# A change to a kernel

A Trainium2 kernel in raw Bass. Each change is traced through the code before it is run; then its result is given, and at the end why.

## The inputs

From the reference program:

~~~python
D_MODEL = 1024
BATCH = 1
SEQ = 256
DEPTH = 1
D_MIX = D_MODEL
GLA_HEADS = 4
GLA_DV = (D_MIX // 2) // GLA_HEADS
GLA_DK = GLA_DV // 2
GLA_LOWRANK = 16
GLA_TAU = 16.0
GLA_CHUNK = 16
ATT_HEADS = 8
ATT_HD = (D_MIX - GLA_HEADS * GLA_DV) // ATT_HEADS
DILATIONS = ((128, 1), (512, 4), (2048, 16))
ATT_BLOCK = 128
N_GROUPS = 4
EXPERTS_PER_GROUP = 8
N_EXPERTS = N_GROUPS * EXPERTS_PER_GROUP
TOP_K = 2
D_FF_EXPERT = 512
MOE_BLOCK = 128
EPS = 1e-6
GLA_QK = GLA_HEADS * GLA_DK
GLA_V = GLA_HEADS * GLA_DV
ATT_W = ATT_HEADS * ATT_HD
IN_SIZES = (GLA_QK, GLA_QK, GLA_V, GLA_V, GLA_LOWRANK, ATT_W, ATT_W, ATT_W)
IN_SPLITS = tuple(sum(IN_SIZES[:i + 1]) for i in range(len(IN_SIZES) - 1))
IN_COLS = sum(IN_SIZES)
CTX_LEN = 256
GRID_W = 64
CHUNK = 64
HG_DK = 128
HG_HEADS = D_MODEL // HG_DK
HG_DV = D_MODEL // HG_HEADS
HG_FDIM = HG_HEADS * HG_DK
HG_VDIM = HG_HEADS * HG_DV
ML_HEADS = 4
ML_DV = D_MODEL // ML_HEADS
ML_DK = ML_DV // 2
ML_QKDIM = ML_HEADS * ML_DK
def setup_inputs(seed=0):
    out = dict(first_inputs(seed))
    for name, value in second_inputs(seed + 1).items():
        if name != "x":
            out[name + "_2"] = value
    return out
def setup_inputs(seed=0):
    import zlib
    import numpy as np
    out = dict(_drawn_inputs(seed))
    spreads = {}
    factors = {'router_group_b': 6.566,
     'router_expert_b': 3.429,
     'ctx_2': 2.771,
     'b_ada_2': 2.693,
     'norm1_g_2': 8.0,
     'norm2_g_2': 11.787,
     'hg_lb_logits_2': 6.852,
     'hg_norm_g_2': 8.0,
     'ml_conv_b_2': 64.0,
     'ml_norm_g_2': 44.694,
     'b_group_2': 20.003,
     'b_router_2': 46.504,
     'final_norm_g_2': 7.995,
     'ml_conv_w_2': 6.702}
    for name, (base, spread) in spreads.items():
        noise = np.random.default_rng([zlib.crc32(name.encode()), seed]).standard_normal(out[name].shape)
        drawn = base * np.exp(spread * noise) if base else spread * noise
        out[name] = jnp.asarray(drawn.astype(out[name].dtype))
    for name, factor in factors.items():
        out[name] = (out[name] * factor).astype(out[name].dtype)
    return out
~~~

## The kernel

This version passes the check below. Parts that the changes do not touch are left out, as marked.

~~~python
from contextlib import ExitStack, contextmanager
import concourse.bass as bass
from concourse import mybir
ALU = mybir.AluOpType
ACT = mybir.ActivationFunctionType
AX_X = mybir.AxisListType.X
F32 = mybir.dt.float32
I32 = mybir.dt.int32
U8 = mybir.dt.uint8
P = 128
D = 1024
T = 256
TT = T // P
KD = D // P
# ... lines 15 to 23 left out
NE, NG, EPG = 32, 4, 8
FF = 512
KF = FF // P
SLOTS = 32
MAXBLK = 2 * T // SLOTS + NE
class Chain:
    def __init__(self, sem):
        self.sem, self.n = sem, 0
# ... lines 32 to 38 left out
def phase(nc, tag):
    sems = []
    with ExitStack() as st:
        def sb(name, shape, dt=F32):
            return st.enter_context(nc.sbuf_tensor(tag + name, shape, dt))
        def sem(name):
            sems.append(nc.alloc_semaphore(tag + name))
            return sems[-1]
        yield st, sb, sem
    nc.clear_and_free_semaphores(sems)
    nc.all_engine_barrier()
def setup(nc, stack):
# ... lines 51 to 54 left out
    c.ring = sb("weight_ring", [P, 6, KD * FF])
    c.h = sb("residual", [P, TT, D])
    c.ident = sb("ident", [P, P])
    c.ones = sb("ones", [P, P])
    c.neg_half = sb("neg_half", [P, 16])
# ... lines 60 to 70 left out
    c.ps = stack.enter_context(nc.psum_tensor("ps", [P, 8, BANK], F32))
    c.vch = Chain(stack.enter_context(nc.semaphore("vector_steps")))
# ... lines 73 to 102 left out
def piece(c, slot, n=FF, k=KD):
    return c.ring[:, slot, 0:k * n].rearrange("p (k n) -> p k n", k=k)
def load_one(c, sp, sems, u, which, W, e=None, third=None):
    e = bass.ds(u, 1) if e is None else e
    slot = 3 * u + which
    if which == 2:
        src = W[2][0, e].rearrange("o (p k) f -> p o (k f)", k=KF)
    else:
        src = W[which][0, e].rearrange("o (p k) f -> p o (k f)", k=KD)
    dst = c.ring[:, slot, :] if u < 2 else third[:, which, :]
    sp.dma_start(dst.rearrange("p (o n) -> p o n", o=1), src).then_inc(sems[slot], 16)
def load_cols(c, sp, sems, slot, w, a):
    sp.dma_start(piece(c, slot), w[0, :, a:a + 512].rearrange("(k p) n -> p k n", p=P)).then_inc(sems[slot], 16)
def row_view(ap, a, b, parts=P):
    return ap[0:1, a:b].to_broadcast([parts, b - a])
PT_GROUPS = [(it, jt, half) for it in range(TT) for jt in range(it + 1) for half in range(2)]
def mixer1(c, t, mod):
    nc, ps, h = c.nc, c.ps, c.h
    with phase(nc, "m1_") as (st, sb, sem):
# ... lines 122 to 128 left out
        stat = sb("stat", [P, 2, 16])
# ... lines 130 to 148 left out
        add = sb("add", [P, TT, T])
# ... lines 150 to 173 left out
        s_sq, s_stat, s_rstd, s_n = sem("squares"), sem("stat"), sem("rstd"), sem("normed")
# ... lines 175 to 209 left out
        def _(sp):
# ... lines 211 to 223 left out
            W = [t[x] for x in ("expert_w1", "expert_w3", "expert_w2")]
            for x in read_order[NX - 6:]:
                sp.wait_ge(*read(x))
                load_one(c, sp, c.s_e1, slots[x] // 3, slots[x] % 3, W)
        @block.gpsimd
        def _(pool):
            link = lambda ins: c.pch(pool, ins)
            pool.memset(c.neg_half[:], -0.5).then_inc(s_zero, 1)
# ... lines 232 to 238 left out
            pool.memset(c.ones[:], 1.0).then_inc(s_iota, 1)
            pool.wait_ge(s_stat, 1)
            pool.wait_ge(s_zero, 1)
            pool.tensor_tensor(stat[:, 1, 0:TT], stat[:, 0, 0:TT], c.neg_half[:, 0:TT], ALU.pow).then_inc(s_rstd, 1)
# ... lines 243 to 245 left out
            pool.dma_start(gn[:], row_view(t["gla_norm_g"], 0, GDV)).then_inc(s_gn, 16)
# ... lines 247 to 251 left out
            pool.tensor_tensor(stat[:, 1, 0:8], stat[:, 0, 0:8], c.neg_half[:, 0:8], ALU.pow).then_inc(s_orstd, 1)
        @block.tensor
        def _(pe):
# ... lines 255 to 287 left out
            def scores(it, heads, bank):
                w = (it + 1) * P
                for a in heads:
                    r = slice((a % 2) * 64, (a % 2) * 64 + 64)
# ... lines 292 to 295 left out
            def p_transposes(g):
                it, jt, half = PT_GROUPS[g]
# ... lines 298 to 302 left out
                for q in range(4):
                    last = pe.transpose(ps[:, g % 4, q * P:(q + 1) * P], src[:, half * 4 + q, jt * P:(jt + 1) * P], c.ident[:])
# ... lines 305 to 319 left out
            def level(l):
# ... lines 321 to 327 left out
                for hh in range(2):
                    for tile in range(TT if l < NLV else 1):
                        for par in range(2):
                            r = slice(par * 64, par * 64 + 64)
# ... lines 332 to 341 left out
            def mod_total(i):
                pe.wait_ge(s_mptk, i + 1)
                for q in range(4):
                    last = pe.matmul(ps[:, 6, (4 * i + q) * 2:(4 * i + q) * 2 + 2], mpart[:, i % 2, q * P:(q + 1) * P], pick[:],
                                     start=False, stop=(i == NP_ - 1 and q == 3), skip_group_check=True)
                last.then_inc(s_msum, 1)
            def mod_piece(i):
                pe.wait_ge(*has_come(ADA + i))
                if i == 0:
# ... lines 351 to 353 left out
                    pe.matmul(ps[:, 6, 0:2 * NC], brow[:], each[:].rearrange("p k r -> p (k r)"), start=True, stop=False, skip_group_check=True)
# ... lines 355 to 414 left out
            def merge(tt, half, ks):
                for k in ks:
                    last = pe.matmul(ps[:, 4 + 2 * half + tt, :], nT[:, k, tt * P:(tt + 1) * P], piece(c, slots[WO + half])[:, k, :],
                                     start=(k == 4), stop=(k == 3))
                return last
            for half in range(2):
                pe.wait_ge(*has_come(WO + half))
# ... lines 422 to 433 left out
            for tt in range(TT):
                pe.wait_ge(s_cT, tt + 1)
                for half in range(2):
                    merge(tt, half, range(4)).then_inc(s_mix, 1)
        @block.scalar
        def _(act):
# ... lines 440 to 446 left out
            act.activation(junk, h[:, 1, :], ACT.Square, accum_out=stat[:, 0, 1:2]).then_inc(s_sq, 1)
            act.wait_ge(s_rstd, 1)
            act.activation(n[:, 1, :], h[:, 1, :], ACT.Copy, scale=stat[:, 1, 1:2]).then_inc(s_n, 1)
# ... lines 450 to 503 left out
            for g, (it, jt, half) in enumerate(PT_GROUPS):
                act.wait_ge(s_PT, g + 1)
                hs = slice(half * 4, half * 4 + 4)
# ... lines 507 to 546 left out
        def _(dve):
# ... lines 548 to 550 left out
            dve.tensor_tensor_reduce(sq[:], h[:, 0, :], h[:, 0, :], 1.0, 0.0, ALU.mult, ALU.add, stat[:, 0, 0:1]).then_inc(s_sq, 1)
            dve.wait_ge(s_sq, 2)
            dve.tensor_scalar(stat[:, 0, 0:TT], stat[:, 0, 0:TT], 1.0 / D, EPS, ALU.mult, ALU.add).then_inc(s_stat, 1)
            dve.wait_ge(s_rstd, 1)
            dve.tensor_scalar(n[:, 0, :], h[:, 0, :], stat[:, 1, 0:1], None, ALU.mult).then_inc(s_n, 1)
# ... lines 556 to 591 left out
            def take_s1(half):
                dve.wait_ge(s_S, half + 2)
                for par in range(2):
                    a = 4 * half + par
                    ins = dve.tensor_tensor(S1[:, a:a + 3:2, :], ps[:, (2, 0)[half] + par, :].rearrange("p (q n) -> p q n", q=2),
# ... lines 597 to 622 left out
            for i in range(2):
                link(dve.tensor_tensor_scan(G[:, i, :], c.ones[:, 0:1].to_broadcast([P, T]), zT[:, i, :],
# ... lines 625 to 658 left out
            for i2 in range(TT):
# ... lines 660 to 662 left out
                link(dve.tensor_reduce(stat[:, 0, i2 * 4:i2 * 4 + 4], sq[:, 0:512].rearrange("p (a n) -> p a n", a=4), AX_X, ALU.add))
            dve.tensor_scalar(stat[:, 0, 0:8], stat[:, 0, 0:8], 1.0 / GDV, EPS, ALU.mult, ALU.add).then_inc(s_ostat, 1)
            dve.wait_ge(s_orstd, 1)
            dve.wait_ge(s_gn, 16)
            for i2 in range(TT):
                o = n[:, i2, 0:512].rearrange("p (a n) -> p a n", a=4)
                link(dve.tensor_tensor(o, o, stat[:, 1, i2 * 4:i2 * 4 + 4][:, :, None].to_broadcast([P, 4, P]), ALU.mult))
                link(dve.tensor_tensor(o, o, gn[:, None, :].to_broadcast([P, 4, P]), ALU.mult))
                dve.tensor_tensor(n[:, i2, 0:512], n[:, i2, 0:512], gr[:, i2, :], ALU.mult).then_inc(s_cat, 1)
            for tt in range(TT):
                for half in range(2):
                    dve.wait_ge(s_mix, 2 * tt + half + 1)
                    link(dve.tensor_tensor(h[:, tt, half * 512:half * 512 + 512], h[:, tt, half * 512:half * 512 + 512],
                                           ps[:, 4 + 2 * half + tt, :], ALU.add))
O_HQ, O_HF, O_HV, O_HG = 0, 1024, 3072, 4096
O_MQ, O_MV, O_MI, O_MG, O_P11, O_P12 = 5120, 6144, 7168, 7184, 8208, 9232
def context(c, t, sb, sem, nT, sq, wide):
    ps = c.ps
# ... lines 681 to 706 left out
    half = sb("ctx_w", [P, 2, KD * 256])
# ... lines 708 to 724 left out
    stat = sb("ctx_stat", [P, 2, TT])
# ... lines 726 to 735 left out
    s_sq, s_rs, s_gm, s_xn = sem("ctx_squares"), sem("ctx_rstd"), sem("ctx_gain"), sem("ctx_normed")
# ... lines 737 to 741 left out
    def sp_group(sp, g):
        a = cols[g]
        sp.dma_start(half[:, g % 2, :].rearrange("p (k n) -> p k n", k=KD),
# ... lines 745 to 760 left out
    def pool_start(pool):
        pool.wait_ge(c.s_small, SMALL)
        pool.tensor_scalar(mcol[:, 1, :], c.modc[:, 1, KD:2 * KD], 1.0, None, ALU.add).then_inc(s_gm, 1)
        pool.wait_ge(s_gm, 1)
        pool.tensor_tensor(mcol[:, 0, :], c.gain2[:, 0, :], mcol[:, 1, :], ALU.mult).then_inc(s_gm, 1)
        pool.wait_ge(s_sq, 2)
        pool.tensor_scalar(stat[:, 0, :], stat[:, 0, :], 1.0 / D, EPS, ALU.mult, ALU.add).then_inc(s_rs, 1)
        pool.wait_ge(s_rs, 1)
        pool.tensor_tensor(stat[:, 1, :], stat[:, 0, :], c.neg_half[:, 0:TT], ALU.pow).then_inc(s_rs, 1)
    def act_squares(act):
        act.wait_ge(s_x, 16)
        for tt in range(TT):
            act.activation(wideF, xc[:, tt, :], ACT.Square, accum_out=stat[:, 0, tt:tt + 1]).then_inc(s_sq, 1)
            if tt == 0:
                act.wait_ge(s_sq, 1)
    def act_scale(act):
        act.wait_ge(s_rs, 2)
        for tt in range(TT):
            act.activation(xc[:, tt, :], xc[:, tt, :], ACT.Copy, scale=stat[:, 1, tt:tt + 1]).then_inc(s_xn, 1)
# ... lines 780 to 786 left out
    def act_rows(act):
        act.wait_ge(s_gm, 2)
# ... lines 789 to 858 left out
    def pe_main(pe, i):
# ... lines 860 to 863 left out
        w = half[:, g % 2, :].rearrange("p (k n) -> p k n", k=KD)
# ... lines 865 to 867 left out
        for j in range(2):
# ... lines 869 to 874 left out
            if kind in ("mv", "hv"):
                mm = pe.matmul(o, c.ones[0:1, :], brow[:, g % 2, :], start=False, stop=True)
# ... lines 877 to 931 left out
        link = lambda ins: c.vch(dve, ins)
        link(dve.memset(Vm[:, :, MDV:VW], 1.0))
        dve.memset(Xc, 0.0).then_inc(s_pad, 1)
    def dve_step(dve, i):
        link = lambda ins: c.vch(dve, ins)
# ... lines 937 to 946 left out
        if i == 2:
            dve.wait_ge(s_ln, 1)
            link(dve.tensor_tensor(LF, LF, az, ALU.subtract))
            one = c.ones[0:MH, 0:1].to_broadcast([MH, T])
# ... lines 951 to 982 left out
        if i in at_step and groups[at_step[i]][0] in ("mk", "hf"):
# ... lines 984 to 997 left out
            else:
# ... lines 999 to 1002 left out
                for j in range(2):
# ... lines 1004 to 1006 left out
                    link(dve.tensor_tensor_scan(fs, fs, c.ones[:, 0:1].to_broadcast([P, T]), 1.0, ALU.mult, ALU.mult))
# ... lines 1008 to 1016 left out
def moe(c, t, w, last):
    nc, ps, h = c.nc, c.ps, c.h
    with phase(nc, w["tag"]) as (st, sb, sem):
        NR = NG + NE
        STATIC = NE - 2
        SETS = w["sets"]
        TURNS = STATIC // SETS
        mod = w.get("mod")
        gain, shift = c.egain, c.eshift
        if mod is not None:
# ... lines 1027 to 1031 left out
        stat = sb("stat", [P, 2, 4])
# ... lines 1033 to 1035 left out
        rb = sb("rb", [P, NR])
        gl = sb("group_logits", [P, TT, NG])
        el = sb("expert_logits", [P, TT, NE])
        tri = sb("tri", [P, P])
# ... lines 1040 to 1045 left out
        ghot = sb("ghot", [P, TT, NG])
        gtmp = sb("gtmp", [P, TT, NG])
# ... lines 1048 to 1050 left out
        both = sb("both", [P, TT, NE])
# ... lines 1052 to 1057 left out
        nblk = sb("nblk", [P, NE])
        nblk_i = sb("nblk_i", [P, NE], I32)
        cum = sb("cum", [P, NE])
        base = sb("base", [P, NE])
        cmp = sb("cmp", [1, MAXBLK - NE, NE])
        eid = sb("eid", [1, MAXBLK - NE])
        eid_i = sb("eid_i", [1, MAXBLK], I32)
        npair = sb("npair", [1, 1])
        npair_i = sb("npair_i", [1, 1], I32)
        wide = sb("wide", [P, 8, P])
        srow = sb("srow", [P, 2, T])
        wrow = sb("wrow", [P, 2, T])
        sp_ = sb("slot_of_partition", [P, 1])
        Gt = sb("Gt", [P, TT, SLOTS])
        Gtmp = sb("Gtmp", [P, TT, SLOTS])
        GwT = sb("GwT", [P, T])
        Gw2 = sb("Gw2", [P, T])
        xg = sb("xg", [P, KD, SLOTS])
        xT = sb("xT", [P, KD, SLOTS])
        act_g = sb("act_g", [P, P])
        g = sb("g", [P, KF, 32])
        gT = sb("gT", [P, KF, 32])
# ... lines 1080 to 1086 stand in the diff
        s_hot, s_pos, s_slot, s_rows, s_rtk = (sem(x) for x in ("hot", "pos_done", "slots", "rows_done", "rows_taken"))
        parts = sq[:, 0:T]
        s_table, s_pad, s_part, s_ptk = sem("block_table"), sem("router_padded"), sem("logit_parts"), sem("parts_taken")
        sems = w["sems"]
        s_w1, s_w3, s_w2 = (sems[x::3] for x in range(3))
        s_half = [sem(f"second_half_in{j}") for j in range(4)]
        third = sb("third_set", [P, 3, KD * FF]) if SETS == 3 else None
        s_up, s_gather, s_comb, s_xm, s_down = (sem(x) for x in (
            "up_done", "gather_done", "combine_done", "x_scaled", "down_done"))
        s_silu, s_xg, s_y = sem("silu_done"), sem("x_transposed"), sem("y_taken")
        s_g, s_gT, s_Gt, s_xT, s_Gw = (sem(x) for x in ("g_ready", "gT_ready", "Gt_ready", "xT_ready", "Gw_ready"))
        s_vo = sem("vector_order")
        s_sum, s_end = sem("end_squares"), sem("end_rows")
        s_out = sem("out_done")
        VO = 5 if x is None else 6
        W = [t[w[x]] for x in ("w1", "w3", "w2")]
        acc = lambda tt, a, b: ps[:, a:b, tt * 256:(tt + 1) * 256]
        def count(eng):
            eng.wait_ge(s_table, 1)
            return eng.value_load(npair_i[0:1, 0:1], min_val=1, max_val=(MAXBLK - STATIC) // 2)
        block = st.enter_context(nc.Block())
        @block.sync
# ... lines 1109 to 1126 stand in the diff
                    sp.dma_start(gate_m[32 * m:32 * m + 32, :], row_view(mod, at, at + 256, 32)).then_inc(s_gm, 16)
            for which in w["late"]:
                load_one(c, sp, sems, 1, which, W)
# ... lines 1130 to 1137 stand in the diff
                sp.wait_ge(s_up, done)
                for half in range(2):
                    cs = slice(half * KD * FF // 2, (half + 1) * KD * FF // 2)
                    for which in range(2):
                        sp.dma_start(c.ring[:, 3 * u + which, cs].rearrange("p (o n) -> p o n", o=1),
                                     W[which][0, e].rearrange("o (p k) f -> p o (k f)", k=KD)[:, :, cs]).then_inc((sems[3 * u + which], s_half[2 * u + which])[half], 16)
                sp.wait_ge(s_down, done)
                load_one(c, sp, sems, u, 2, W, e)
            pairs = count(sp)
            er = sp.alloc_register(w["tag"] + "expert")
            def expert_of(i):
                sp.load(er, eid_i[0:1, bass.ds(i, 1)])
                return bass.ds(sp.snap(er), 1)
            with sp.Fori(0, pairs) as q:
                for u in range(2):
                    load_last(u, expert_of(2 * q + (STATIC + u)), 2 * q + (STATIC + u - 1))
            if last:
                o = t["out"].rearrange("b (t p) d -> p (b t) d", p=P)
                for tt in range(TT):
                    sp.wait_ge(s_end, tt + 1)
                    sp.dma_start(o[:, tt, :], n[:, tt, :]).then_inc(s_out, 16)
                sp.wait_ge(s_out, 16 * TT)
            else:
                sp.wait_ge(s_up, 2 * pairs + STATIC)
                for p in (0, 1, 3):
                    m2_load(c, sp, t, p)
                sp.wait_ge(s_down, 2 * pairs + STATIC)
                m2_load(c, sp, t, 2)
        @block.gpsimd
        def _(pool):
# ... lines 1168 to 1181 stand in the diff
            pool.tensor_tensor(stat[:, 1, 0:TT], stat[:, 0, 0:TT], c.neg_half[:, 0:TT], ALU.pow).then_inc(s_rstd, 1)
        @block.tensor
        def _(pe):
            pe.wait_ge(s_n, 2)
            for b in range(4):
                for q in range(4):
# ... lines 1188 to 1194 stand in the diff
                    pe.wait_ge((s_nTa, s_nTd)[(k // 2) % 2], k // 4 + 1)
                j = k % 2
                mm = pe.matmul(ps[RW * j:RW * j + RW, 4, 0:T], rw[:, k, :], nT[:, k, :], start=(k < 2), stop=(k >= KD - 2))
            mm.then_inc(s_part, 1)
            pe.wait_ge(s_g, 1)
            for tt in range(TT):
                mm = pe.matmul(ps[:, 5, tt * RW:(tt + 1) * RW], parts[:, tt * P:(tt + 1) * P], halves, start=True, stop=True)
            mm.then_inc(s_lg, 1)
            def residual():
                for m in range(4):
                    mm = pe.matmul(ps[:, m, :].rearrange("p (t n) -> p t n", t=TT), c.ident[:], h[:, :, m * 256:(m + 1) * 256],
                              start=True, stop=False, skip_group_check=True)
                mm.then_inc(s_comb, 1)
            if x is not None:
# ... lines 1209 to 1219 stand in the diff
                        mm = pe.matmul(ps[32 * j:32 * j + 32, 5, 0:256], Gt[:, tt, :], n[:, tt, j * 256:(j + 1) * 256],
                                       start=(tt == 0), stop=(tt == TT - 1))
                mm.then_inc(s_gather, 1)
            def combine():
                for tt in range(TT):
                    for m in range(4):
                        r = slice(32 * m, 32 * m + 32)
                        mm = pe.matmul(ps[:, m, tt * 256:(tt + 1) * 256], GwT[r, tt * P:(tt + 1) * P], y[r, :],
                                       start=False, stop=False, skip_group_check=True)
                mm.then_inc(s_comb, 1)
            pe.wait_ge(s_Gt, 1)
            gather()
            def expert(i, q, u):
                here = c.ring[:, 3 * u:3 * u + 3, :] if u < 2 else third[:]
                w13 = here[:, 0:2, :].rearrange("p w (k f) -> p w k f", k=KD)
                w2 = here[:, 2, :].rearrange("p (k f) -> p k f", k=KF)
                known = isinstance(i, int)
                pe.wait_ge(s_xT, i + 1)
                pe.wait_ge(s_g, i + 1)
                for k in range(KD):
# ... lines 1240 to 1245 stand in the diff
                            pe.wait_ge(s_w3[u], 16 * q + (16 * TURNS + 16))
                        else:
                            pe.wait_ge(s_half[2 * u], 16 * q + 16)
                            pe.wait_ge(s_half[2 * u + 1], 16 * q + 16)
                    for j in range(4):
# ... lines 1251 to 1256 stand in the diff
                    if x is not None:
                        x.pe_taken(pe)
                    residual()
                elif x is not None and known:
                    x.pe_early(pe, i)
                pe.wait_ge(s_Gt, i + 2)
                pe.wait_ge(s_y, i + 1)
                gather()
                if not first:
                    pe.wait_ge(s_Gw, i + 1)
                    combine()
                    if x is not None and known and not second:
                        x.pe_main(pe, i)
                pe.wait_ge(s_gT, i + 1)
                pe.wait_ge(s_xg, i + 2)
                pe.wait_ge(s_w2[u], 16 * q + 16 if known else 16 * q + (16 * TURNS + 16))
                for j in range(KF):
                    for m in range(4):
                        mm = pe.matmul(ps[32 * m:32 * m + 32, 5, 0:256], gT[:, j, :],
                                       w2[:, j, m * 256:(m + 1) * 256], start=(j == 0), stop=(j == KF - 1))
                mm.then_inc(s_down, 1)
                if first:
# ... lines 1279 to 1282 left out
                if x is not None and second:
# ... lines 1284 to 1287 left out
            for i in range(STATIC):
                expert(i, i // SETS, i % SETS)
            pairs = count(pe)
            with pe.Fori(0, pairs) as q:
                for u in range(2):
                    expert(2 * q + (STATIC + u), q, u)
            pe.wait_ge(s_Gw, 2 * pairs + (STATIC + 1))
            pe.wait_ge(s_y, 2 * pairs + (STATIC + 1))
            combine()
        @block.scalar
        def _(act):
            junk = nT[:, 0:4].rearrange("p k n -> p (k n)")
            act.activation(junk, h[:, 1, :], ACT.Square, accum_out=stat[:, 0, 1:2]).then_inc(s_sq, 1)
            act.wait_ge(s_rstd, 1)
            act.activation(n[:, 1, :], h[:, 1, :], ACT.Copy, scale=stat[:, 1, 1:2]).then_inc(s_n, 1)
            act.wait_ge(c.s_gain, w["gains"])
            for b in (0, 2):
                act.wait_ge(s_tr, b + 1)
                for k in (2 * b, 2 * b + 1):
                    src = ps[:, b, (k % 2) * T:(k % 2 + 1) * T]
                    if mod is None:
# ... lines 1309 to 1312 left out
            if x is not None:
# ... lines 1314 to 1317 left out
            if x is not None:
# ... lines 1319 to 1321 left out
            gated = ACT.Silu if x is None else ACT.Sigmoid
            act.activation(act_g[:], c.ones[:], gated).then_inc(s_y, 1)
            def expert(i):
                known = isinstance(i, int)
                act.wait_ge(s_up, i + 1)
# ... lines 1327 to 1329 left out
                if x is not None and known:
# ... lines 1331 to 1335 left out
                second = known and i == 1
                if x is not None and second:
                    take_y()
                    x.act_gates(act)
                if x is not None and known:
                    x.act_main(act, i)
                if mod is None and not second:
                    take_y()
            for i in range(STATIC):
                expert(i)
            pairs = count(act)
            with act.Fori(0, pairs) as q:
                for u in range(2):
                    expert(2 * q + (STATIC + u))
            act.wait_ge(s_comb, 2 * pairs + (STATIC + 1))
            for tt in range(TT):
                act.activation(nT[:, 4 * tt:4 * tt + 3, :], acc(tt, 0, 3), ACT.Square, accum_out=part[:, tt, 0:1]).then_inc(s_sum, 1)
            if not last:
                for tt in range(TT):
                    act.wait_ge(s_end, tt + 1)
                    act.activation(n[:, tt, :], h[:, tt, :], ACT.Square, accum_out=c.hsq[:, tt:tt + 1]).then_inc(s_out, 1)
        @block.vector
        def _(dve):
            link = lambda ins: c.vch(dve, ins)
            dve.tensor_tensor_reduce(sq[:], h[:, 0, :], h[:, 0, :], 1.0, 0.0, ALU.mult, ALU.add, stat[:, 0, 0:1]).then_inc(s_sq, 1)
            dve.wait_ge(s_sq, 2)
            dve.tensor_scalar(stat[:, 0, 0:TT], stat[:, 0, 0:TT], 1.0 / D, EPS, ALU.mult, ALU.add).then_inc(s_stat, 1)
            dve.wait_ge(s_rstd, 1)
            dve.tensor_scalar(n[:, 0, :], h[:, 0, :], stat[:, 1, 0:1], None, ALU.mult).then_inc(s_n, 1)
            dve.wait_ge(c.s_gain, w["gains"])
            for b in (1, 3):
                dve.wait_ge(s_tr, b + 1)
                for k in (2 * b, 2 * b + 1):
                    src = ps[:, b, (k % 2) * T:(k % 2 + 1) * T]
                    if mod is None:
                        ins = dve.tensor_scalar(nT[:, k, :], src, gain[:, 0, k:k + 1], None, ALU.mult)
# ... lines 1372 to 1378 stand in the diff
                dve.transpose(xg[:], ps[:, 5, 0:256].rearrange("p (s k) -> p k s", k=KD)).then_inc(s_xg, 1)
                dve.wait_ge(s_xg, j + 1)
                if mod is None:
                    dve.tensor_tensor(xT[:], xg[:], by_k(gain), ALU.mult).then_inc(s_xT, 1)
                else:
                    dve.tensor_tensor(xT[:], xg[:], by_k(gain), ALU.mult).then_inc(s_xm, 1)
                    dve.wait_ge(s_xm, j + 1)
                    dve.tensor_tensor(xT[:], xT[:], by_k(shift), ALU.add).then_inc(s_xT, 1)
            dve.wait_ge(s_part, 1)
            dve.tensor_copy(parts, ps[:, 4, 0:T]).then_inc(s_g, 1)
            dve.wait_ge(s_lg, 1)
            logits = ps[:, 5, 0:TT * RW].rearrange("p (t n) -> p t n", t=TT)
            dve.tensor_tensor(gl[:], logits[:, :, 0:NG], rb[:, None, 0:NG].to_broadcast([P, TT, NG]), ALU.add).then_inc(s_lgtk, 1)
            dve.tensor_tensor(el[:], logits[:, :, NE:RW], rb[:, None, NG:NR].to_broadcast([P, TT, NE]), ALU.add).then_inc(s_lgtk, 1)
            dve.wait_ge(s_lgtk, 2)
            dve.wait_ge(s_iota, 1)
            wide_of = lambda x, m: x[:, :, None].to_broadcast([P, TT, m])
            row_of = lambda x, m: x[:, None, 0:m].to_broadcast([P, TT, m])
            def first_max(vals, m, vmax, tmp, idx, onehot):
                link(dve.tensor_reduce(vmax, vals, AX_X, ALU.max))
                link(dve.tensor_tensor(tmp, vals, wide_of(vmax, m), ALU.is_lt))
                link(dve.scalar_tensor_tensor(tmp, tmp, 1000.0, row_of(ie, m), ALU.mult, ALU.add))
                link(dve.tensor_reduce(idx, tmp, AX_X, ALU.min))
                link(dve.tensor_tensor(onehot, row_of(ie, m), wide_of(idx, m), ALU.is_equal))
            first_max(gl[:], NG, gm[:], gtmp[:], gidx[:], ghot[:])
            dve.tensor_tensor(gtmp[:], gl[:], wide_of(gm, NG), ALU.subtract).then_inc(s_gd, 1)
            link(dve.tensor_scalar(ghot[:], ghot[:], 1.0, 1e30, ALU.subtract, ALU.mult))
            by_group = lambda v: v[:].rearrange("p t (g e) -> p (t g) e", g=NG)
            link(dve.tensor_tensor(by_group(em), by_group(el), ghot[:].rearrange("p t g -> p (t g)")[:, :, None].to_broadcast([P, TT * NG, EPG]), ALU.add))
            first_max(em[:], NE, topv[:, 0, :], etmp[:], topi[:], hot[:, 0])
            link(dve.scalar_tensor_tensor(em[:], hot[:, 0], -3e30, em[:], ALU.mult, ALU.add))
            first_max(em[:], NE, topv[:, 1, :], etmp[:], topi[:], hot[:, 1])
            dve.tensor_tensor(both[:], hot[:, 0], hot[:, 1], ALU.add).then_inc(s_hot, 1)
            dve.tensor_tensor(gate[:, 0, :], topv[:, 1, :], topv[:, 0, :], ALU.subtract).then_inc(s_vd, 1)
            dve.wait_ge(s_ge, 1)
            link(dve.tensor_reduce(gprob[:], gtmp[:], AX_X, ALU.add))
            link(dve.tensor_scalar(ip_i[:], ip_i[:], SLOTS - 1, None, ALU.bitwise_and))
            dve.wait_ge(s_pos, 1)
            link(dve.tensor_copy(pos[:], ps[:, 4, 0:2 * NE].rearrange("p (t e) -> p t e", t=TT)))
# ... lines 1418 to 1424 stand in the diff
            link(dve.tensor_tensor_scan(cum[:], c.ones[:, 0:NE], nblk[:], 0.0, ALU.mult, ALU.add))
            link(dve.tensor_tensor(base[:], cum[:], nblk[:], ALU.subtract))
            link(dve.tensor_tensor(base[:], base[:], ie[:], ALU.subtract))
            take_x(0)
            link(dve.tensor_scalar(base[:], base[:], float(SLOTS), float(SLOTS * (NE - 1)), ALU.mult, ALU.add))
            link(dve.tensor_scalar(over[:], pos[:], float(SLOTS), None, ALU.is_ge))
            link(dve.tensor_tensor(over[:], over[:], row_of(base, NE), ALU.mult))
            link(dve.scalar_tensor_tensor(pos[:], row_of(ie, NE), float(SLOTS), pos[:], ALU.mult, ALU.add))
            link(dve.tensor_tensor(pos[:], pos[:], over[:], ALU.add))
            for ch in range(2):
                link(dve.tensor_tensor(etmp[:], hot[:, ch], pos[:], ALU.mult))
                link(dve.tensor_reduce(slot[:, ch, :], etmp[:], AX_X, ALU.add))
            def one_hots(link):
                for tt in range(TT):
                    ins = dve.tensor_scalar(Gtmp[:, tt, :], ie[:], slot[:, 0, tt:tt + 1], None, ALU.is_equal)
                link(ins)
                for tt in range(TT):
                    ins = dve.scalar_tensor_tensor(Gt[:, tt, :], ie[:], slot[:, 1, tt:tt + 1], Gtmp[:, tt, :], ALU.is_equal, ALU.add)
                ins.then_inc(s_Gt, 1)
            dve.wait_ge(s_ve, 1)
            link(dve.tensor_scalar(gate[:, 0, :], gate[:, 1, :], 1.0, None, ALU.add))
# ... lines 1446 to 1455 left out
            link(dve.tensor_scalar(slot[:], slot[:], -float(SLOTS), None, ALU.add))
# ... lines 1457 to 1459 left out
            link(dve.tensor_scalar(slot[:], slot[:], -float(SLOTS), None, ALU.add))
            link(dve.tensor_copy(sp_[:], ip_i[:]))
            def rows():
                dve.wait_ge(s_rows, 1)
                if x is not None:
# ... lines 1465 to 1468 left out
            def block_table():
# ... lines 1470 to 1472 left out
                link(dve.tensor_scalar(eid_i[:, NE:], eid[:], float(NE - 1), None, ALU.min))
                link(dve.tensor_copy(eid_i[:, 0:NE], ie[0:1, :]))
                link(dve.tensor_scalar(npair[:], cum[0:1, NE - 1:NE], float(NE + 1 - STATIC), None, ALU.add))
                link(dve.tensor_copy(npair_i[:], npair[:]))
                dve.tensor_scalar(npair_i[:], npair_i[:], 1, None, ALU.logical_shift_right).then_inc(s_table, 1)
            def expert(i):
# ... lines 1479 to 1482 left out
                if x is not None:
# ... lines 1484 to 1506 left out
                step(VO - 1, dve.tensor_scalar(slot[:], slot[:], -float(SLOTS), None, ALU.add))
                dve.wait_ge(s_Gw, i + 2)
                step(VO, dve.tensor_scalar(sp_[:], sp_[:], float(SLOTS), None, ALU.add))
                if x is not None and isinstance(i, int):
# ... lines 1511 to 1513 left out
                if mod is not None:
                    dve.wait_ge(s_down, i + 1)
                    dve.tensor_tensor(y[:], ps[:, 5, 0:256], gate_m[:], ALU.mult).then_inc(s_y, 1)
            if mod is not None:
                dve.wait_ge(s_gm, 64)
            for i in range(STATIC):
                expert(i)
            pairs = count(dve)
            with dve.Fori(0, pairs) as q:
                for u in range(2):
                    expert(2 * q + (STATIC + u))
            dve.wait_ge(s_comb, 2 * pairs + (STATIC + 1))
# ... lines 1526 to 1530 left out
            link(dve.tensor_reduce(stat[:, 0, 0:TT], part[:], AX_X, ALU.add))
            dve.tensor_scalar(stat[:, 0, 0:TT], stat[:, 0, 0:TT], 1.0 / D, EPS, ALU.mult, ALU.add).then_inc(s_stat, 1)
            dve.wait_ge(s_rstd, 2)
            dve.wait_ge(s_frow, 16)
            by_m = lambda ap: ap.rearrange("p (m n) -> p m n", m=4)
            for tt in range(TT):
                dst = n[:, tt, :] if last else h[:, tt, :]
                dve.scalar_tensor_tensor(by_m(dst), acc(tt, 0, 4), stat[:, 1, tt:tt + 1], by_m(frow[:]), ALU.mult, ALU.mult).then_inc(s_end, 1)
# ... lines 1539 to 1544 left out
def mixer2(c, t, mod):
    nc, ps, h = c.nc, c.ps, c.h
    with phase(nc, "m2_") as (st, sb, sem):
# ... lines 1548 to 1552 left out
        S, C, mctx, lb, oml = c.S, c.C, c.mctx, c.lb, c.oml
# ... lines 1554 to 1557 left out
        FT = sb("FT", [P, 4128 + 2048])
# ... lines 1559 to 1561 left out
        s4, s5 = c.ring[:, 4, :], c.ring[:, 5, :]
# ... lines 1563 to 1574 left out
        gate_in = FT[:, 0:4 * D].rearrange("p (t h n) -> p t h n", t=TT, h=2)[:, :, 1, :]
# ... lines 1576 to 1597 left out
        stat = sb("stat", [P, 2, 16])
# ... lines 1599 to 1603 left out
        tri = sb("tri", [P, 2, P])
# ... lines 1605 to 1609 left out
        s_gm, s_stat, s_rstd, s_n, s_tr, s_nT, s_nTp = (sem(a) for a in ("gain", "stat", "rstd", "normed", "n_tr", "nT", "nT_permuted"))
# ... lines 1611 to 1618 left out
        s_tri, s_kq, s_mbk, s_mx, s_E, s_pt, s_num, s_r, s_cmb = (sem("ml_" + a) for a in (
            "tri", "kq", "M_row", "max_done", "E", "PT", "num", "r", "combined"))
# ... lines 1621 to 1626 left out
        def queries_of(l, x, tile):
# ... lines 1628 to 1630 left out
            return bass.AP(at.tensor, at.offset, [list(at.ap[0])] + [r_ for r_ in runs if r_[1] > 1])
# ... lines 1632 to 1656 left out
        def _(sp):
# ... lines 1658 to 1660 left out
            W = [t[x] for x in ("w_gate_2", "w_up_2", "w_down_2")]
            sp.wait_ge(s_B, 8)
            load_one(c, sp, c.s_e2, 0, 2, W)
            load_one(c, sp, c.s_e2, 1, 0, W)
            sp.wait_ge(s_yt, 8)
            load_one(c, sp, c.s_e2, 1, 1, W)
            sp.wait_ge(s_eg, 1)
            load_one(c, sp, c.s_e2, 1, 2, W)
            sp.wait_ge(s_out, 2)
            load_one(c, sp, c.s_e2, 0, 0, W)
            sp.wait_ge(s_out, 4)
            load_one(c, sp, c.s_e2, 0, 1, W)
        @block.gpsimd
        def _(pool):
            link = lambda ins: c.pch(pool, ins)
            b = t["b_in_2"]
            def bias_row(q):
                a = M2_PIECES[(6, 7, 8, 9, 12, 13, 14, 15)[q]][1]
                pool.dma_start(bv[:, q % 2, :], row_view(b, a, a + 512)).then_inc(s_bv[q % 2], 16)
            pool.tensor_scalar(mcol[:, 1, :], c.modc[:, 0, KD:2 * KD], 1.0, None, ALU.add).then_inc(s_gm, 1)
            pool.wait_ge(s_gm, 1)
            pool.tensor_tensor(mcol[:, 0, :], mcol[:, 0, :], mcol[:, 1, :], ALU.mult).then_inc(s_gm, 1)
            pool.wait_ge(s_stat, 1)
            pool.tensor_tensor(stat[:, 1, 0:TT], stat[:, 0, 0:TT], c.neg_half[:, 0:TT], ALU.pow).then_inc(s_rstd, 1)
            pool.dma_start(hrow, row_view(t["hg_norm_g_2"], 0, D)).then_inc(s_hrow, 16)
            bias_row(0)
            bias_row(1)
            link(pool.memset(tri[:], 1.0))
            pool.affine_select(out=tri[:, 0, :], in_=tri[:, 0, :], compare_op=ALU.is_ge, fill=0.0, base=0,
                               pattern=[[1, P]], channel_multiplier=-1).then_inc(s_tri, 1)
            pool.affine_select(out=tri[:, 1, :], in_=tri[:, 1, :], compare_op=ALU.is_ge, fill=0.0, base=0,
# ... lines 1692 to 1707 left out
            pool.tensor_tensor(stat[:, 1, :], stat[:, 0, :], c.neg_half[:], ALU.pow).then_inc(s_yr, 1)
            pool.wait_ge(s_y, 2)
            pool.dma_start(grow_m, row_view(t["ml_norm_g_2"], 0, D)).then_inc(s_grow, 16)
# ... lines 1711 to 1718 left out
            pool.tensor_tensor(mstat[:, 1, :], mstat[:, 0, :], c.neg_half[:, 0:8], ALU.pow).then_inc(s_ymr, 1)
            pool.dma_start(g1, row_view(mod, 2 * D, 3 * D)).then_inc(s_g1, 16)
# ... lines 1721 to 1726 left out
        def _(pe):
# ... lines 1728 to 1758 left out
            def unit(m):
# ... lines 1760 to 1768 left out
                for q in range(4):
                    x = hg * 4 + q
                    for tile in range(TT):
                        o = ps[:, 2 * (m % 3) + tile, q * P:(q + 1) * P]
                        this, other = slice(tile * P, (tile + 1) * P), slice(P - tile * P, T - tile * P)
# ... lines 1774 to 1812 left out
            for hg in range(2):
                for tile in range(TT):
                    this = slice(tile * P, (tile + 1) * P)
# ... lines 1816 to 1881 left out
            for m, (d, a) in enumerate(munits):
# ... lines 1883 to 1885 left out
                for tile in range(TT):
                    this = slice(tile * P, (tile + 1) * P)
# ... lines 1888 to 1917 left out
            for half in range(2):
                w = arrived(pe, 24 + half)
                for tile in range(TT):
                    for k in range(KD):
                        mm = pe.matmul(ps[:, 4 + 2 * half + tile, :], yT[:, k, tile * P:(tile + 1) * P], w[:, k, :],
# ... lines 1923 to 1925 left out
        def _(act):
            act.wait_ge(s_gm, 2)
# ... lines 1928 to 1951 left out
            for l in range(2, NLV):
                for hg in range(2):
                    act.wait_ge(s_kr, 2 * (l - 2) + hg + 1)
                    hs = slice(hg * 4, hg * 4 + 4)
# ... lines 1956 to 1961 left out
            act.activation(gate, gate_in, ACT.Silu).then_inc(s_silu, 1)
# ... lines 1963 to 2028 left out
        def _(dve):
            link = lambda ins: c.vch(dve, ins)
            dve.tensor_scalar(stat[:, 0, 0:TT], c.hsq[:], 1.0 / D, EPS, ALU.mult, ALU.add).then_inc(s_stat, 1)
            dve.wait_ge(s_rstd, 1)
            for tt in range(TT):
                dve.tensor_scalar(n[:, tt, :], h[:, tt, :], stat[:, 1, tt:tt + 1], None, ALU.mult).then_inc(s_n, 1)
# ... lines 2035 to 2064 left out
            def heads(hg):
                return slice(hg * 4, hg * 4 + 4)
# ... lines 2067 to 2088 left out
            def tokens(j):
# ... lines 2090 to 2093 left out
                cs = slice((q % 2) * 512, (q % 2) * 512 + 512)
                dst = V[:, tile, cs] if j < 4 else gate_in[:, tile, cs]
                dve.tensor_tensor(dst, ps[:, 6 + j % 2, :], bv[:, q % 2, :], ALU.add).then_inc(s_ttk, 1)
                if tile == 1:
                    dve.wait_ge(s_ttk, j + 1)
                    dve.tensor_copy(mark[:], c.ones[:, 0:1]).then_inc(s_bvu, 1)
# ... lines 2100 to 2156 left out
            one = c.ones[0:MH, 0:1].to_broadcast([MH, T])
# ... lines 2158 to 2167 left out
            for hg in range(2):
                for tile in range(TT):
# ... lines 2170 to 2173 left out
                    link(dve.tensor_reduce(stat[:, 0, tile * 8 + hg * 4:tile * 8 + hg * 4 + 4],
                                           sqs.rearrange("p (a n) -> p a n", a=4), AX_X, ALU.add))
            dve.tensor_scalar(stat[:, 0, :], stat[:, 0, :], 1.0 / HDV, EPS, ALU.mult, ALU.add).then_inc(s_ys, 1)
# ... lines 2177 to 2182 left out
            for tile in range(TT):
                yv = y[:, tile, :].rearrange("p (a n) -> p a n", a=HH)
                link(dve.tensor_tensor(yv, yv, stat[:, 1, tile * 8:tile * 8 + 8][:, :, None].to_broadcast([P, HH, HDV]), ALU.mult))
# ... lines 2186 to 2188 left out
            def values(j):
# ... lines 2190 to 2200 left out
                if tile == 1 and q < 2:
                    dve.wait_ge(s_vtk, j + 1)
                    dve.tensor_copy(mark[:], c.ones[:, 0:1]).then_inc(s_bvu, 1)
# ... lines 2204 to 2226 left out
            for m, (d, a) in enumerate(munits):
# ... lines 2228 to 2231 left out
                for tile in range(TT):
                    this = slice(tile * P, (tile + 1) * P)
                    ins = dve.tensor_tensor(e[:, tile, this], e[:, tile, this], tri[:, d, :], ALU.mult)
# ... lines 2235 to 2261 left out
            for tile in range(TT):
                for a in range(MH):
                    hv = slice(a * MDV, (a + 1) * MDV)
# ... lines 2265 to 2283 left out
            for half in range(2):
                cs = slice(half * 512, half * 512 + 512)
                for tile in range(TT):
                    dve.wait_ge(s_out, 2 * half + tile + 1)
                    link(dve.tensor_tensor(hx, ps[:, 4 + 2 * half + tile, :], g1[:, cs], ALU.mult))
                    link(dve.tensor_tensor(h[:, tile, cs], h[:, tile, cs], hx, ALU.add))
EXPERTS_1 = dict(tag="e1_", g="norm2_g", gw="router_group_w", gb="router_group_b", ew="router_expert_w",
                 eb="router_expert_b", w1="expert_w1", w3="expert_w3", w2="expert_w2", fg="final_norm_g")
EXPERTS_2 = dict(tag="e2_", g="norm2_g_2", gw="w_group_2", gb="b_group_2", ew="w_router_2",
                 eb="b_router_2", w1="w_gate_2", w3="w_up_2", w2="w_down_2", fg="final_norm_g_2")
def two_blocks(nc, t, mod):
    with ExitStack() as stack:
        c = setup(nc, stack)
        mixer1(c, t, mod)
        with ExitStack() as st:
# ... lines 2299 to 2302 left out
            moe(c, t, dict(EXPERTS_1, sets=2, gains=GAIN, sems=c.s_e1, late=(0, 1), context=True), False)
            mixer2(c, t, mod)
        moe(c, t, dict(EXPERTS_2, sets=3, gains=3 * GAIN, mod=mod[0:1, :], sems=c.s_e2, late=()), True)
# ... lines 2306 to 2327 left out
~~~

## The check

Each version is built for the chip and then run in the instruction-level simulator with its race detector on. The run must end, and the outputs must be finite and agree with the reference within bounds. A version can fail by a data race, a semaphore race, a deadlock, NaN or inf, wrong values, a read of memory that it has not written, or a refusal by the build. The simulator fills memory that was never written with NaN and refuses most reads of bytes that still belong to an earlier tile.

## Change 1, to the kernel above

~~~diff
--- before.py
+++ after.py
@@ -1080,7 +1080,8 @@
         halves = gT[:, 0:2, :].rearrange("p a n -> p (a n)")
         y = sb("y", [P, 256])
         x = context(c, t, sb, sem, nT, sq, wide) if "context" in w else None
-        s_router, s_frow, s_gm = sem("router_in"), sem("final_row_in"), sem("gate_in")
+        s_router, s_rb, s_frow, s_gm = sem("router_in"), sem("router_bias_in"), sem("final_row_in"), sem("gate_in")
+        s_first, s_uph, s_tot = [sem(f"first_half_in{j}") for j in range(2)], sem("half_up_done"), sem("totals_done")
         s_sq, s_stat, s_rstd, s_n = sem("squares"), sem("stat"), sem("rstd"), sem("normed")
         s_tr, s_nTa, s_nTd, s_lg, s_lgtk = sem("tr"), sem("nT_even"), sem("nT_odd"), sem("lg_done"), sem("lg_taken")
         s_gd, s_ge, s_vd, s_ve, s_iota = (sem(x) for x in ("gdiff", "gexp", "vdiff", "vexp", "iota"))
@@ -1109,18 +1110,26 @@
         def _(sp):
             sp.dma_start(rw[:, :, NE:RW], t[w["ew"]][0].rearrange("(k p) e -> p k e", p=P)).then_inc(s_router, 16)
             sp.dma_start(rw[:, :, 0:NG], t[w["gw"]][0].rearrange("(k p) e -> p k e", p=P)).then_inc(s_router, 16)
-            sp.dma_start(rb[:, 0:NG], row_view(t[w["gb"]], 0, NG)).then_inc(s_router, 16)
-            sp.dma_start(rb[:, NG:NR], row_view(t[w["eb"]], 0, NE)).then_inc(s_router, 16)
             if x is not None:
                 x.sp_start(sp)
             def load_expert(u, e, done):
-                if done is not None:
-                    sp.wait_ge(s_up, done)
-                load_one(c, sp, sems, u, 0, W, e, third)
-                load_one(c, sp, sems, u, 1, W, e, third)
+                if done == 1:
+                    for half in range(2):
+                        sp.wait_ge((s_uph, s_up)[half], 1)
+                        cs = slice(half * KD * FF // 2, (half + 1) * KD * FF // 2)
+                        for which in range(2):
+                            sp.dma_start(c.ring[:, which, cs].rearrange("p (o n) -> p o n", o=1),
+                                         W[which][0, e].rearrange("o (p k) f -> p o (k f)", k=KD)[:, :, cs]).then_inc((s_first, sems)[half][which], 16)
+                else:
+                    if done is not None:
+                        sp.wait_ge(s_up, done)
+                    load_one(c, sp, sems, u, 0, W, e, third)
+                    load_one(c, sp, sems, u, 1, W, e, third)
                 if done is not None:
                     sp.wait_ge(s_down, done)
                 load_one(c, sp, sems, u, 2, W, e, third)
+            for i in range(2, SETS):
+                load_expert(i, bass.ds(i, 1), None)
             if mod is not None:
                 for m in range(4):
                     at = 5 * D + m * 256
@@ -1130,8 +1139,8 @@
             if x is not None:
                 x.sp_late(sp)
             sp.dma_start(frow[:], t[w["fg"]].rearrange("(o d) -> o d", o=1).to_broadcast([P, D])).then_inc(s_frow, 16)
-            for i in range(2, STATIC):
-                load_expert(i % SETS, bass.ds(i, 1), i - SETS + 1 if i >= SETS else None)
+            for i in range(SETS, STATIC):
+                load_expert(i % SETS, bass.ds(i, 1), i - SETS + 1)
                 if x is not None:
                     x.sp_step(sp, i)
             def load_last(u, e, done):
@@ -1168,14 +1177,16 @@
             link = lambda ins: c.pch(pool, ins)
             pool.memset(rw[:, :, NG:NE], 0.0).then_inc(s_pad, 1)
             pool.tensor_tensor(halves, c.ident[:, 0:RW], c.ident[:, RW:P], ALU.add).then_inc(s_pad, 1)
+            pool.wait_ge(s_stat, 1)
+            pool.tensor_tensor(stat[:, 1, 0:TT], stat[:, 0, 0:TT], c.neg_half[:, 0:TT], ALU.pow).then_inc(s_rstd, 1)
+            pool.dma_start(rb[:, 0:NG], row_view(t[w["gb"]], 0, NG)).then_inc(s_rb, 16)
+            pool.dma_start(rb[:, NG:NR], row_view(t[w["eb"]], 0, NE)).then_inc(s_rb, 16)
             link(pool.iota(ie[:], [[1, NE]], base=0, channel_multiplier=0, allow_small_or_imprecise_dtypes=True))
             link(pool.iota(ibx[:], [[1, MAXBLK - NE]], base=0, channel_multiplier=0, allow_small_or_imprecise_dtypes=True))
             link(pool.iota(ip_i[:], [[0, 1]], base=0, channel_multiplier=1))
             link(pool.memset(tri[:], 1.0))
             pool.affine_select(out=tri[:], in_=tri[:], compare_op=ALU.is_gt, fill=0.0, base=0,
                                pattern=[[1, P]], channel_multiplier=-1).then_inc(s_iota, 1)
-            pool.wait_ge(s_stat, 1)
-            pool.tensor_tensor(stat[:, 1, 0:TT], stat[:, 0, 0:TT], c.neg_half[:, 0:TT], ALU.pow).then_inc(s_rstd, 1)
             if x is not None:
                 x.pool_start(pool)
             pool.wait_ge(s_stat, 2)
@@ -1188,7 +1199,7 @@
                     k, tt = 2 * b + q // 2, q % 2
                     mm = pe.transpose(ps[:, b, q * P:(q + 1) * P], n[:, tt, k * P:(k + 1) * P], c.ident[:])
                 mm.then_inc(s_tr, 1)
-            pe.wait_ge(s_router, 64)
+            pe.wait_ge(s_router, 32)
             pe.wait_ge(s_pad, 2)
             for k in range(KD):
                 if k % 2 == 0:
@@ -1209,11 +1220,10 @@
                 x.pe_transposes(pe)
             pe.wait_ge(s_hot, 1)
             pe.wait_ge(s_iota, 1)
-            pe.matmul(ps[:, 4, 0:NE], tri[:], both[:, 0, :], start=True, stop=True)
-            pe.matmul(ps[:, 4, NE:2 * NE], c.ones[:], both[:, 0, :], start=True, stop=False)
-            pe.matmul(ps[:, 4, NE:2 * NE], tri[:], both[:, 1, :], start=False, stop=True)
-            pe.matmul(ps[:, 4, 2 * NE:3 * NE], c.ones[:], both[:, 0, :], start=True, stop=False)
-            pe.matmul(ps[:, 4, 2 * NE:3 * NE], c.ones[:], both[:, 1, :], start=False, stop=True).then_inc(s_pos, 1)
+            pe.matmul(ps[:, 4, 0:2 * NE], tri[:], both[:].rearrange("p t e -> p (t e)"), start=True, stop=False, skip_group_check=True)
+            pe.matmul(ps[:, 4, NE:2 * NE], c.ones[:], both[:, 0, :], start=False, stop=True, skip_group_check=True).then_inc(s_pos, 1)
+            pe.matmul(ps[:, 6, 0:NE], c.ones[:], both[:, 0, :], start=True, stop=False, skip_group_check=True)
+            pe.matmul(ps[:, 6, 0:NE], c.ones[:], both[:, 1, :], start=False, stop=True, skip_group_check=True).then_inc(s_tot, 1)
             def gather():
                 for tt in range(TT):
                     for j in range(4):
@@ -1240,6 +1250,9 @@
                     if known and k == 0:
                         pe.wait_ge(s_w1[u], 16 * q + 16)
                         pe.wait_ge(s_w3[u], 16 * q + 16)
+                        if i == SETS:
+                            pe.wait_ge(s_first[0], 16)
+                            pe.wait_ge(s_first[1], 16)
                     elif not known and k % 4 == 0:
                         if k == 0:
                             pe.wait_ge(s_w1[u], 16 * q + (16 * TURNS + 16))
@@ -1251,6 +1264,8 @@
                         mm = pe.matmul(ps[32 * j:32 * j + 32, 4, 0:256].rearrange("p (w f) -> p w f", w=2),
                                        xT[:, k, :], w13[:, :, k, j * P:(j + 1) * P],
                                        start=(k == 0), stop=(k == KD - 1))
+                    if known and i == 0 and k == KD // 2 - 1:
+                        mm.then_inc(s_uph, 1)
                 mm.then_inc(s_up, 1)
                 first, second = known and i == 0, known and i == 1
                 if first:
@@ -1372,7 +1387,7 @@
                     else:
                         ins = dve.tensor_scalar(nT[:, k, :], src, gain[:, 0, k:k + 1], shift[:, 0, k:k + 1], ALU.mult, ALU.add)
                 ins.then_inc(s_nTd, 1)
-            dve.wait_ge(s_router, 64)
+            dve.wait_ge(s_rb, 32)
             by_k = lambda v: v[:, 1, :, None].to_broadcast([P, KD, SLOTS])
             def take_x(j):
                 dve.wait_ge(s_gather, j + 1)
@@ -1418,7 +1433,8 @@
             for tt in range(TT):
                 ins = dve.tensor_scalar(Gt[:, tt, :], ie[:], pos[:, tt, 0:1], both[:, tt, 0:1], ALU.is_equal, ALU.mult)
             ins.then_inc(s_Gt, 1)
-            link(dve.tensor_scalar(nblk[:], ps[:, 4, 2 * NE:3 * NE], float(SLOTS - 1), float(SLOTS), ALU.add, ALU.max))
+            dve.wait_ge(s_tot, 1)
+            link(dve.tensor_scalar(nblk[:], ps[:, 6, 0:NE], float(SLOTS - 1), float(SLOTS), ALU.add, ALU.max))
             link(dve.tensor_copy(nblk_i[:], nblk[:]))
             link(dve.tensor_scalar(nblk_i[:], nblk_i[:], SLOTS.bit_length() - 1, None, ALU.logical_shift_right))
             link(dve.tensor_scalar(nblk[:], nblk_i[:], 1.0, None, ALU.subtract))
~~~

### Trace

1. The hunks in order.
 - New semaphores `s_rb`, `s_first[0..1]`, `s_uph`, `s_tot`.
 - SP: the two `rb` loads go; `load_expert` gets a split branch for `done == 1` (ring slots 0 and 1); sets 2 up to `SETS` load before `gate_m`; the static loop starts at `SETS`.
 - Pool: the `pow` moves ahead of the iotas; the `rb` loads arrive on its queue.
 - PE: `s_router` 64 becomes 32; the prefix matmuls are regrouped in bank 4, and totals move to bank 6 with `s_tot`.
 - PE expert: extra waits at `i == SETS`, and `s_uph` at k = 3 of expert 0.
 - DVE: waits `s_rb` 32 and `s_tot` 1, and reads totals from bank 6.

2. Router inputs. SP now issues two DMAs on `s_router`, 2 x 16 = 32, and PE waits 32, so both parts of `rw` have landed; the padding `rw[:, :, NG:NE]` still comes through `s_pad` 2. `rb` is written by two Pool DMAs on `s_rb`, total 32. The first printed reads of `rb` are the DVE adds into `gl` and `el`, after `dve.wait_ge(s_rb, 32)`. Only the full sum meets that wait, so the engine-by-engine increments that the Trainium skill describes in "DMA: Bandwidth & Descriptors" cannot satisfy it early. The broadcast-source form on Pool matches the operand form of `gn[:]` in mixer1, needs no transpose, and is a plain copy that SWDGE may issue.

3. Did DVE need `rw` from its old wait? Its printed work after it copies out `parts` and reads logits, `rb` and gains. Logits come through `s_part` and `s_lg`, which PE raises only after its own router wait. Nothing is lost.

4. Pool reordering. `pow` waits `s_stat` 1, raised by DVE after `s_sq` 2, which comes from ACT and DVE. Neither has waited on an iota by then; DVE's `s_iota` wait is much later. No cycle arises. `c.neg_half` was filled in mixer1, and the phase barrier stands between. The iotas, `tri` memset and `affine_select` keep their relative order and links, and `s_iota` still ends them. The second `s_stat` increment comes at the phase's end, so the first wait has one meaning.

5. Split load, SETS = 2. At i = 2: u = 0, done = 2 - 2 + 1 = 1. Half 0 covers elements 0 to 2047 of each slot, which is k = 0..3 in the `(k f)` layout; half 1 is 2048 to 4095, k = 4..7. SP waits `s_uph` 1, raised by the last j matmul at k = `KD // 2 - 1` = 3 of expert 0. The skill page "TensorE: Matmul & The Clock Gate" states that matmuls complete in program order, so all reads of k 0..3 are finished. PE meanwhile reads only k 4..7. Half 1 waits `s_up` 1. Slot 2 waits `s_down` 1, as before.

6. Can expert 2 read early? It has q = 1, u = 0: it waits `s_w1[0]` and `s_w3[0]` at 32. The initial loads gave 16 each, the second halves give the other 16, and `s_first[0]`, `s_first[1]` at 16 cover the first halves. The condition `i == SETS` holds exactly for the expert with the split load. With SETS = 3, i = 3 gives u = 0, done = 1, q = 1: same values. The next load of set 0, i = 2 * SETS, waits `s_up` at SETS + 1, so PE has consumed the earlier counts.

7. Totals for the dynamic part. TURNS is 15 for SETS = 2 and 10 for SETS = 3. The split branch adds 16 once to each of `sems[0]` and `sems[1]`, just as `load_one` did, so `16 * TURNS + 16` on later trips still agrees. The first halves stay off those semaphores.

8. The moved third-set load. With SETS = 3, i = 2 calls `load_one` with u = 2, destination `third`, slots 6 to 8; done is None, so no wait. With SETS = 2 the range is empty. The loop from `SETS` then begins at 3 for the second MoE; the dropped `sp_step` call for i = 2 matters only with a context, where SETS is 2 and i = 2 is still in the loop.

9. Prefix sums. The first matmul writes bank 4 columns 0..63 as tri x both, start=True. The second adds ones x both[0] to columns 32..63 with start=False. By "PSUM — Partial Sum Buffer" in the Trainium skill, the first sets those columns' bits, so the second accumulates. Result: tile 0 has tri.both0, tile 1 has tri.both1 + ones.both0, the old values. `both[:]` is contiguous [P, 64], so the flattening is legal. Bank 4 previously held `parts`, copied before `s_g` 1, for which PE waited. `s_pos` on the second matmul covers the first by matmul order.

10. Totals in bank 6: ones.both0 + ones.both1, columns 0..31, the same sum. Does anything else hold bank 6? The main transposes use banks 0..3, logits 4 and 5. The context transposes are in left-out lines; `x.pe_taken(pe)` is called immediately before `residual()`, which overwrites banks 0..3, and `[P, TT, D]` transposed fills four banks, so the printed evidence places them there. The exact bank line is not printed. `pe_main` begins only after expert 0.

11. Can PE overwrite totals before DVE reads them? The DVE read follows `s_tot` 1 and precedes `take_x(0)`. That raises `s_xT`, and expert 0 waits `s_xT` 1 before its later work. Between, PE does only `gather()` in bank 5. DVE copying `pos` from bank 4 while PE writes bank 6 touches different banks. Could the new wait lock? Both totals matmuls are issued before PE's `s_Gt` wait, and need only `s_hot` and `s_iota`; it closes.

12. Phase end. `s_rb`, `s_tot`, `s_first` and `s_uph` each have a consumer that waits for their full count, so the clears follow all increments. No SBUF buffer is added.

13. Weighing. No certain fault appears. The riskiest new access is the totals pair in bank 6, which rests on the context's transposes being elsewhere; the `pe_taken` before `residual()` supports this, and `s_tot` with `s_xT` closes the rest. The half-slot overwrite is closed by `s_uph` and `s_first`. The forecast is a pass, with a small residue for a bank use in unprinted lines.

Verdict before the run: it passes the check (chance of passing: 86 in 100).

### Result

The version passed the check. It also gave the right result on a Trainium2 chip.

## Why change 1 passed

A near version failed with a data race:

~~~text
PsumBankConflict: PSUM bank conflict (core 0): DVE READ(ps) and the earlier PE WRITE(ps) both use PSUM bank 4, partitions 0-31, and nothing orders them: the earlier instruction is PE instruction #546 and engine DVE is only synchronized with PE instructions through #544.
Prior Instruction I-1551 :  PE Matmult out=[dt.float32@ps_set+2112:[[4096, 128], [1, 32]]] in=[dt.float32@e1_both_set+32:[[64, 128], [1, 32]], dt.float32@ones_set:[[128, 128], [1, 128]]] start_tensor_calc=False stop_tensor_calc=True tile_size=(128, 128) tile_position=(0, 0)  update:S[e1_totals_done]++1
[cut]
~~~

From that version to this one:

~~~diff
--- before.py
+++ after.py
@@ -1223,6 +1223,6 @@
             pe.matmul(ps[:, 4, 0:2 * NE], tri[:], both[:].rearrange("p t e -> p (t e)"), start=True, stop=False, skip_group_check=True)
             pe.matmul(ps[:, 4, NE:2 * NE], c.ones[:], both[:, 0, :], start=False, stop=True, skip_group_check=True).then_inc(s_pos, 1)
-            pe.matmul(ps[:, 4, 2 * NE:3 * NE], c.ones[:], both[:, 0, :], start=True, stop=False, skip_group_check=True)
-            pe.matmul(ps[:, 4, 2 * NE:3 * NE], c.ones[:], both[:, 1, :], start=False, stop=True, skip_group_check=True).then_inc(s_tot, 1)
+            pe.matmul(ps[:, 6, 0:NE], c.ones[:], both[:, 0, :], start=True, stop=False, skip_group_check=True)
+            pe.matmul(ps[:, 6, 0:NE], c.ones[:], both[:, 1, :], start=False, stop=True, skip_group_check=True).then_inc(s_tot, 1)
             def gather():
                 for tt in range(TT):
@@ -1435,5 +1435,5 @@
             ins.then_inc(s_Gt, 1)
             dve.wait_ge(s_tot, 1)
-            link(dve.tensor_scalar(nblk[:], ps[:, 4, 2 * NE:3 * NE], float(SLOTS - 1), float(SLOTS), ALU.add, ALU.max))
+            link(dve.tensor_scalar(nblk[:], ps[:, 6, 0:NE], float(SLOTS - 1), float(SLOTS), ALU.add, ALU.max))
             link(dve.tensor_copy(nblk_i[:], nblk[:]))
             link(dve.tensor_scalar(nblk_i[:], nblk_i[:], SLOTS.bit_length() - 1, None, ALU.logical_shift_right))
~~~

The place most likely to break was the split of the prefix and total matmuls into two signals. In the passing version `s_pos` rises on the second matmul into bank 4, which is the last of this group there, and the totals go to `ps[:, 6, 0:NE]`. DVE's `pos` copy from `ps[:, 4, 0:2 * NE]`, after `dve.wait_ge(s_pos, 1)`, can therefore overlap the totals matmuls only from another bank. `dve.wait_ge(s_tot, 1)` then orders the totals read.

The near version kept the totals in bank 4. Its message names the PE write at offset 2112, which is 4 x 512 + 64, so bank 4 column 2 * NE, with `update:S[e1_totals_done]`. DVE was synchronized only through PE #544, while the write is #546, two matmuls later. The DVE read is likely the `pos` copy, since the read of totals would have waited for #546.

The columns do not overlap, but the message applies the rule by bank and partitions. The PSUM page of the Trainium skill states the same rule for the chip: two engines on one bank and quadrant at once collide, even at disjoint columns. In the kernel before the change, `s_pos` stood on the last totals matmul, so all of bank 4's writes were finished before the copy.

The trace in hindsight. The forecast was right. Step 11 decided it: DVE copies `pos` from bank 4 "while PE writes bank 6 touches different banks". Step 10 rested on left-out context lines for the earlier users of bank 6; the pass settles that doubt for the simulator, and the stated chip run gave the right result.

Step 12 holds as well. `s_uph` is raised once in each MoE, and SP waits 1 on it; the waits on `s_first`, `s_rb` and `s_tot` also match their full counts, at 16 for each of the two, 32 and 1.

To carry over. When a change moves a semaphore increment to an earlier matmul of a group, check that the matmuls left after it write no PSUM bank and quadrant that the released engine touches without a further wait that covers them, even at disjoint columns.
